# A change to a kernel

A Trainium2 kernel in raw Bass. Each change is traced through the code before it is run; then its result is given, and at the end why.

## The inputs

From the reference program:

~~~python
D_MODEL = 1024
BATCH = 1
SEQ = 512
DEPTH = 2
CHUNK = 64
N_MIXERS = 2
N_A = (DEPTH + 1) // 2
N_B = DEPTH // 2
D_RNN = D_MODEL
RG_BLOCKS = 4
RG_BW = D_RNN // RG_BLOCKS
CONV_W = 4
RG_C = 8.0
SB_HEADS = 16
SB_HEAD_DIM = D_MODEL // SB_HEADS
Q_BLOCK = 128
D_FF = int(math.ceil(8 * D_MODEL / 3 / 256) * 256)
RMS_EPS = 1e-6
GRID_W = 64
HEAD_DIM = 64
BLOCK = 128
A_HEADS = 8
A_KV = 2
B_HEADS = 8
B_KV = 2
WINDOW = 128
C_HEADS = 16
NA_ROWS = 8
NA_COLS = 16
MEM_LEN = 256
M_HEADS = 4
M_HEAD_DIM = 128
MEM_W = M_HEADS * M_HEAD_DIM
REL_BUCKETS = 32
REL_MAX_DIST = 128
ROPE_THETA = 10000.0
EPS = 1e-6
MIX_EVEN = A_HEADS * HEAD_DIM + B_HEADS * HEAD_DIM + MEM_W
MIX_ODD = C_HEADS * HEAD_DIM + MEM_W
SPLIT_EVEN = [A_HEADS * HEAD_DIM, A_KV * HEAD_DIM, A_KV * HEAD_DIM,
              B_HEADS * HEAD_DIM, B_KV * HEAD_DIM, B_KV * HEAD_DIM,
              MEM_W, MIX_EVEN]
IN_EVEN = sum(SPLIT_EVEN)
IN_ODD = sum(SPLIT_ODD)
N_EVEN = (DEPTH + 1) // 2
def setup_inputs(seed=0):
    out = dict(first_inputs(seed))
    for name, value in second_inputs(seed + 1).items():
        if name != "x":
            out[name + "_2"] = value
    return out
def setup_inputs(seed=0):
    import zlib
    import numpy as np
    out = dict(_drawn_inputs(seed))
    spreads = {}
    factors = {'norm_mix_g': 3.058,
     'norm_ffn_g': 2.798,
     'a_b_r': 8.0,
     'a_b_i': 8.0,
     'final_g': 2.829,
     'norm_gain_2': 5.211,
     'mem_norm_gain_2': 8.0,
     'q_norm_a_2': 8.0,
     'k_norm_a_2': 8.0,
     'sink_b_2': 8.0,
     'rel_bias_2': 3.503}
    for name, (base, spread) in spreads.items():
        noise = np.random.default_rng([zlib.crc32(name.encode()), seed]).standard_normal(out[name].shape)
        drawn = base * np.exp(spread * noise) if base else spread * noise
        out[name] = __import__('jax').numpy.asarray(drawn.astype(out[name].dtype))
    for name, factor in factors.items():
        out[name] = (out[name] * factor).astype(out[name].dtype)
    return out
~~~

## The kernel

This version passes the check below. Parts that the changes do not touch are left out, as marked.

~~~python
import math
from contextlib import ExitStack
import numpy as np
import concourse.bass as bass
from concourse import mybir
ACT = mybir.ActivationFunctionType
ALU = mybir.AluOpType
AX = mybir.AxisListType
F32 = mybir.dt.float32
F32R = mybir.dt.float32r
P = 128
S = 512
D = 1024
KD = D // P
# ... lines 15 to 17 left out
DH = 64
MEM = 256
# ... lines 20 to 25 left out
BW = 384
# ... lines 27 to 47 left out
def wait(eng, sem, value):
    if not isinstance(value, int) or value > 0:
        eng.wait_ge(sem, value)
STICK, GQA, WIN, MEMA, NBR = "stick", "gqa", "win", "mem", "nbr"
SEGS = [("stick", STICK, 8), ("gqa", GQA, 4), ("win", WIN, 4), ("mem0", MEMA, 2), ("nbr", NBR, 8), ("mem1", MEMA, 2)]
STEP0, OUT0, IN0, NRM0 = {}, {}, {}, {}
_g = _o = _i = _r = 0
for _s, _kind, _n in SEGS:
    STEP0[_s], OUT0[_s], IN0[_s], NRM0[_s] = _g, _o, _i, _r
# ... lines 57 to 61 left out
Y0 = {"rg": 0, "ffn0": 8, "sb": 30, "ffn1": 38, "even": 60, "odd": 72}
X0 = {n: 8 * i for i, n in enumerate(("rg_out", "down0a", "down0b", "sb_out", "down1a", "down1b", "even_out", "odd_out"))}
NORMS = {n: i for i, n in enumerate(("mem", "mix0", "ffn0", "mix1", "ffn1", "final", "even", "odd", "final2"))}
SQUARES = {n: 8 * (i if i < NORMS["even"] else i - 1) for n, i in NORMS.items()}
ROOTS = {n: max(0, MEM // P + (S // P) * (i - 1)) for n, i in NORMS.items()}
SPLITS = {n: 8 * i for i, n in enumerate(("mem", "mix0", "ffn0", "mix1", "ffn1", "even", "odd"))}
# ... lines 68 to 74 left out
def key_chunks(kind, b):
    if kind == STICK:
        return list(range(b + 1))
    if kind == GQA:
        return list(range(4))
# ... lines 80 to 85 stand in the diff
def program(nc, a):
    with ExitStack() as ctx:
        def sb(name, shape, dt=F32):
            return ctx.enter_context(nc.sbuf_tensor(name, shape, dt))
        def sem(name):
# ... lines 91 to 104 left out
        sq = sb("sq", [P, 2, S])
# ... lines 106 to 113 left out
        ht = sb("ht", [P, 2, S])
# ... lines 115 to 118 left out
        stat = sb("stat", [P, 5, 8])
        scr = sb("scr", [P, 12864])
        blk_mean, swap, below = consts[:, 0, :], consts[:, 1, :], consts[:, 2, :]
        def part(off, n, w):
            return scr[:, off:off + n * w].rearrange("p (n w) -> p n w", n=n)
        memX, memV, memO = part(0, KD, MEM), part(2048, 2, MEM), part(2560, 4, MEM)
        memHh = Yh[:, 8:12, :].rearrange("p a b -> p (a b)").rearrange("p (m s) -> p m s", s=MEM)
        memHl = Yl[:, 8:12, :].rearrange("p a b -> p (a b)").rearrange("p (m s) -> p m s", s=MEM)
        xp, xc, gr, gi = part(0, 2, 516), part(1032, 2, S), part(2056, 2, S), part(3080, 2, S)
        ga, gt, ge, hs, yr = part(4104, 2, S), part(5128, 2, S), part(6152, 2, S), part(7176, 2, S), part(8200, 2, S)
        wri = scr[:, 9224:10248].rearrange("p (g k n) -> p g k n", g=2, k=2)
        a2, lt = part(10248, 2, S), part(11272, 8, 8)
        QT, KT, VT, Vn = part(0, 2, S), part(1024, 2, S), part(2048, 2, S), part(3072, 2, S)
        Pb = part(4096, 4, S)
        PT = part(6144, 2, 4 * S)
        KT2 = part(10240, 2, S)
        ropes = part(11264, 2, S)
        rope_c, rope_s = ropes[:, 0, :], ropes[:, 1, :]
        beta, keep = part(10240, 2, S), part(11264, 2, S)
# ... lines 138 to 144 stand in the diff
        yt, xr = acc, gx
        ps = [ctx.enter_context(nc.psum_tensor(f"ps{i}", [P, S], F32)) for i in range(8)]
        d_memk, d_memv = dram("d_memk", (2, P, 4, MEM)), dram("d_memv", (2, P, 2, S))
        d_rel = dram("d_rel", (8, S))
        w_in = [sem("w_in0"), sem("w_in1")]
# ... lines 150 to 154 left out
        sq_ok, acc_ok = sem("sq_ok"), sem("acc_ok")
# ... lines 156 to 168 left out
        t_s, t_nm, t_e, t_p, t_t, t_pt = (sem(n) for n in ("t_s", "t_nm", "t_e", "t_p", "t_t", "t_pt"))
        t_in, t_nr = sem("t_in"), sem("t_nr")
        t_av = sem("t_av")
        v_tp, v_ok = sem("v_tp"), sem("v_ok")
        sb_ok, yt_ok = sem("sb_ok"), sem("yt_ok")
# ... lines 174 to 178 left out
        em_ok = sem("em_ok")
# ... lines 180 to 182 left out
        def v_col(name, i=0):
            return vec[:, VEC[name] + i:VEC[name] + i + 1]
        @block.sync
        def _(sp):
            def load(u, slot, src):
                wait(sp, w_lo, u - 1)
# ... lines 189 to 207 left out
        def _(pool):
# ... lines 209 to 226 left out
            pool.wait_ge(t_p, STEP0["gqa"])
            pool.wait_ge(t_av, STEP0["gqa"] // 4)
# ... lines 229 to 235 left out
            for i in range(4):
                if i >= 2:
                    pool.wait_ge(sb_ok, 8 * (i - 1))
                for h in range(2):
                    row = bass.AP(d_rel.tensor, (2 * i + h) * S, [[1, P], [1, BW]])
                    pool.dma_start(Ew[:, 2 * (i % 2) + h, :], row).then_inc(ew_in[i % 2], 16)
            def load_mem(layer, seg, n_v):
                pool.wait_ge(t_s, STEP0[seg])
# ... lines 244 to 246 left out
                pool.dma_start(memKa, d_memk[layer]).then_inc(m_in, 16)
                pool.dma_start(memVa, d_memv[layer]).then_inc(m_in, 16)
            load_mem(0, "win", 8 + 8 + 2)
            def load_bias(head, hp):
                for r in range(8):
# ... lines 252 to 279 stand in the diff
            def products(slot, bank, k, kc, rh, rl, n, first_k=0):
                hi, lo = Wh[:, slot, k * P:(k + 1) * P], Wl[:, slot, k * P:(k + 1) * P]
                pe.matmul(bank[:, 0:n], hi, rh[:, k, :], start=(k == 0), stop=False)
                pe.matmul(bank[:, 0:n], hi, rl[:, k, :], start=False, stop=False)
                return pe.matmul(bank[:, 0:n], lo, rh[:, k, :], start=False, stop=(k == kc - 1))
            def unit(u, slot, bank, kc=KD, rh=Hh, rl=Hl, n=S, ready=None, after=None):
                pe.wait_ge(w_lo, u + 1)
                for k in range(kc):
                    if ready:
                        pe.wait_ge(ready[0], ready[1] + k + 1)
                    mm = products(slot, bank, k, kc, rh, rl, n)
                    if k == kc - 1:
                        mm.then_inc(w_used, 1)
# ... lines 293 to 297 left out
            def mean_square(name, n=S, later=False):
                pe.wait_ge(acc_ok, SQUARES[name] + 8)
                if NORMS[name] == 0:
                    pe.wait_ge(c_in, 6 * 16)
                for c in range(n // P):
                    mm = pe.matmul(ps[6][:, c:c + 1], acc[:, c * P:(c + 1) * P], ones[:, 0:1], start=True, stop=True)
                mm.then_inc(ms_ok, 1)
                if not later:
                    spread(name, n)
            def spread(name, n=S, diag=rstd, bank=ps[6]):
                for c in range(n // P):
                    pe.wait_ge(rs_ok, ROOTS[name] + c + 1)
                    mm = pe.matmul(bank[:, c * P:(c + 1) * P], ones[:, :], diag[:, c * P:(c + 1) * P],
                                   start=True, stop=True)
                mm.then_inc(bc_ok, 1)
            def out_proj(name, kc, ybase):
                u0, x0 = UNIT0[name], X0[name]
                wait(pe, x_ok, x0)
                for m in range(2):
                    unit(u0 + m, m, ps[4 + m], kc, Yh, Yl, ready=(y_ok, ybase) if m == 0 else None)
                with pe.Fori(1, 4) as it:
                    for m in range(2):
                        pe.wait_ge(x_ok, 2 * it + (x0 + m - 1))
                        unit(2 * it + (u0 + m), m, ps[4 + m], kc, Yh, Yl)
            def ffn_in(name, chunks, p0, ready):
                u0 = UNIT0[name]
                def chunk(c, par):
                    wait(pe, s_prod, c + (p0 - 1))
# ... lines 326 to 329 left out
                else:
                    wait(pe, s_prod, p0 - 1)
                    first_units(u0, (ps[0], ps[2]), ready)
                chunk(1, 1)
                with pe.Fori(1, chunks // 2) as it:
                    for par in range(2):
                        chunk(2 * it + par, par)
            def transpose_v(vt, n):
                for c in range(n):
# ... lines 339 to 367 stand in the diff
            def values(g, par, h, o):
                pe.wait_ge(t_pt, g + 1)
                wait(pe, yt_ok, o)
                m = 2 * par + h
                for c in range(2):
                    mm = pe.matmul(ps[6][:, :], memVa[:, c, m * P:(m + 1) * P], PT[:, h, c * S:(c + 1) * S],
                                   start=(c == 0), stop=(c == 1), skip_group_check=True)
                mm.then_inc(t_av, 1)
            def values_pair(kind, g, par, o, grp, v_need):
                pe.wait_ge(t_pt, g + 1)
                pe.wait_ge(v_ok, v_need)
                wait(pe, yt_ok, o)
                for c in range(4):
                    q0, q1 = query_range(kind, c)
                    for h in range(2):
                        vb, off = {STICK: (par, h), NBR: (par, h), GQA: (0, grp), WIN: (1, grp)}[kind]
                        mm = pe.matmul(ps[6][64 * h:64 * h + 64, q0:q1],
                                       Vn[:, vb, c * P + 64 * off:c * P + 64 * off + 64], PT[:, h, c * S + q0:c * S + q1],
                                       start=(c == 0), stop=(c == 3), skip_group_check=True)
                        if c == 3:
                            mm.then_inc(t_av, 1)
            def pump(j, nu, u0, t0, slot0):
                for x in range(j * nu, (j + 1) * nu):
# ... lines 391 to 394 left out
                    mm = products((slot0 + q) % 2, ps[(slot0 + q) % 2], k, KD, Hh, Hl, S)
                    if k == 7:
                        mm.then_inc(w_used, 1)
# ... lines 398 to 405 left out
            for i in range(2, 16):
                wait(pe, taken, i - 3)
                unit(i, i % 2, ps[i % 4], KD, memHh, memHl, MEM)
                if i % 8 > 4 or i == 8:
                    nv = i - 5 if i <= 8 else i - 9
                    pe.wait_ge(taken, i)
                    wait(pe, v_ok, nv)
# ... lines 413 to 421 left out
            for n in range(RB):
                for q in range(4):
                    if q < 2:
                        wait(pe, xe_ok, 2 * n + q - 1)
                    else:
                        wait(pe, gs_ok, 2 * n + q - 3)
# ... lines 428 to 432 left out
                wait(pe, ri_ok, 4 * n)
                if n == 0:
                    pe.wait_ge(v_ok, 8)
                for t in range(4):
                    for k in range(2):
                        mm = pe.matmul(ps[4 + t][:, :], wri[:, t // 2, k, (t % 2) * P:(t % 2 + 1) * P], xc[:, k, :],
                                       start=(k == 0), stop=(k == 1))
                    mm.then_inc(ri_mm, 1)
# ... lines 441 to 449 left out
            def pairs8(seg, kind, name, nu, nv0):
                g0, o0, ub, tb = STEP0[seg], OUT0[seg], UNIT0[name], TAKEN0[name]
# ... lines 452 to 454 left out
                def pair(i, par, first, last):
                    n_pump = (0 if kind == STICK else 1) if last else nu
                    for j in range(8):
# ... lines 458 to 461 left out
                        if j == 1:
                            pe.wait_ge(taken, nu * i + (tb + 3))
                            wait(pe, v_ok, i + nv0)
# ... lines 465 to 472 left out
                with pe.Fori(0, 3) as it:
                    pair(2 * it + 1, 1, False, False)
                    pair(2 * it + 2, 0, False, False)
                pair(7, 1, False, True)
                g = g0 + 64
# ... lines 478 to 480 left out
            def mem_heads(seg, name, first_q):
                plain_units(name, first_q, 4)
                pe.wait_ge(taken, TAKEN0[name] + first_q + 4)
                pe.wait_ge(m_in, 32 * (1 if seg == "mem0" else 2))
                g0 = STEP0[seg]
# ... lines 486 to 492 stand in the diff
                            turn(MEMA, g - 2, (j - 2) % 8)
                        if j in (2, 6) and g - 3 >= g0:
                            hd = 2 * i + (j - 6) // 4
                            values(g - 3, hd // 2, hd % 2, OUT0[seg] + hd)
                turn(MEMA, g0 + 14, 6)
                turn(MEMA, g0 + 15, 7)
                values(g0 + 15, 1, 1, OUT0[seg] + 3)
            pairs8("stick", STICK, "sb_qkv", 3, 8)
            out_proj("sb_out", KD, Y0["sb"])
            ffn(1)
            def two_mean_squares():
                mean_square("final", later=True)
                pe.wait_ge(acc2_ok, KD)
                for c in range(4):
                    mm = pe.matmul(ps[7][:, c:c + 1], sg[:, c * P:(c + 1) * P], ones[:, 0:1], start=True, stop=True)
                mm.then_inc(ms_ok, 1)
            ub, tb = UNIT0["even_in"], TAKEN0["even_in"]
            def head_mean(n):
                pe.wait_ge(qs_ok, n)
                for c in range(4):
                    mm = pe.matmul(ps[7][:, 2 * c:2 * c + 2], sq[:, 0, c * P:(c + 1) * P], blk_mean[:, 0:P:DH],
                                   start=True, stop=True)
                mm.then_inc(qa_ms, 1)
            def head_spread(r):
                pe.wait_ge(qa_rs, r + 1)
                for c in range(4):
                    mm = pe.matmul(ps[7][:, c * P:(c + 1) * P], rstd[:, c * P:(c + 1) * P], ident[:, :],
                                   start=True, stop=True)
                mm.then_inc(qa_bc, 1)
            def swap_halves(r):
                pe.wait_ge(qa_qn, r + 1)
                pe.matmul(ps[7][:, :], swap, ht[:, 0, :], start=True, stop=True).then_inc(qa_sw, 1)
# ... lines 525 to 582 left out
        def _(act):
            def split(u, slot, kc):
# ... lines 585 to 587 left out
                wait(act, w_used, u - 1)
                act.activation(Wh[:, slot, 0:kc * P], Wr[:, slot, 0:kc * P], ACT.Copy).then_inc(w_hi, 1)
            def square(norm, m, src, n=S):
                wait(act, acc_ok, SQUARES[norm] + m - 1)
                act.activation(sq[:, m % 2, 0:n], src, ACT.Square).then_inc(sq_ok, 1)
# ... lines 593 to 596 left out
            def row_scale(norm, dst=rt, bank=ps[6], n=S):
                act.wait_ge(bc_ok, NORMS[norm] + 1)
                act.activation(dst[:, 0:n], bank[:, 0:n], ACT.Copy).then_inc(r_ok, 1)
            def chunk_hi(dst, src, gain):
                act.activation(dst, src, ACT.Copy, scale=gain).then_inc(hh_ok, 1)
            def out_proj(name, norm):
                u0, x0 = UNIT0[name], X0[name]
                for m in range(KD):
# ... lines 605 to 607 left out
                    if norm:
# ... lines 609 to 615 left out
                        if norm == "final":
                            wait(act, acc2_ok, m - 1)
                            act.activation(ht[:, m % 2, :], X[:, m, :], ACT.Square, scale=v_col("final", m)).then_inc(sg2_ok, 1)
            def ffn_in(name, chunks, p0, ybase, begun=False):
                u0 = UNIT0[name]
                def body(c, par, kc0, kc1):
                    split(2 * c + u0, 0, kc0)
                    act.wait_ge(s_gate, c + p0)
                    act.activation(sq[:, par, :], sq[:, par, :], ACT.Silu).then_inc(s_silu, 1)
                    split(2 * c + (u0 + 1), 1, kc1)
                    act.wait_ge(s_prod, c + p0)
                    act.activation(Yh[:, c - 1, :], ht[:, par, :], ACT.Copy).then_inc(yh_ok, 1)
                body(1, 0, 0 if begun else KD, KD)
                with act.Fori(1, chunks // 2) as it:
                    for par in range(2):
                        body(2 * it + par, 1 - par, KD, KD)
                body(chunks, 1, kc_of(u0 + 2 * chunks), kc_of(u0 + 2 * chunks + 1))
            def ffn(layer, norm):
                p0, y0 = 22 * layer, Y0[f"ffn{layer}"]
                root(f"ffn{layer}")
                split(UNIT0[f"gu{layer}a"] + 2, 0, KD)
                row_scale(f"ffn{layer}")
                ffn_in(f"gu{layer}a", FFA, p0, y0, True)
                out_proj(f"down{layer}a", None)
# ... lines 640 to 646 stand in the diff
                    wait(act, t_p, g - 1)
                    act.activation(beta[:, j % 2, 0:width], bank[:, 0:width], ACT.Sigmoid, scale=DH ** -0.5)
                    act.activation(keep[:, j % 2, 0:width], bank[:, 0:width], ACT.Sigmoid, scale=-DH ** -0.5)\
                        .then_inc(t_e, 1)
# ... lines 651 to 657 stand in the diff
                else:
                    wait(act, t_t, g - 3)
                    act.activation(Pb[:, x, 0:width], bank[:, 0:width], ACT.Exp, bias=stat[:, 1, j:j + 1],
# ... lines 661 to 670 stand in the diff
                act.activation(Yh[:, chunk, :], yt[:, :], ACT.Copy).then_inc(yh_ok, 1)
            def copy_v(nv, par):
                act.wait_ge(v_tp, nv)
                act.activation(Vn[:, par, :], ps[7][:, :], ACT.Copy).then_inc(v_ok, 1)
            split(0, 0, KD)
# ... lines 676 to 678 left out
            for m in range(KD):
                chunk_hi(memHh[:, m, :], memX[:, m, :], v_col("memg", m))
                square("mem", m, memX[:, m, :], MEM)
            root("mem", MEM)
            split(2, 0, KD)
            row_scale("mem", rm, n=MEM)
            def store_v(i):
                act.wait_ge(v_tp, (i - 3) if i < 8 else (i - 7))
                wait(act, m_st[i % 4], 16 * (i // 4))
                act.activation(memO[:, i % 4, :], ps[7][:, 0:MEM], ACT.Copy).then_inc(v_ok, 1)
# ... lines 689 to 705 left out
            act.activation(lt[:, 1, :], lt[:, 0, :], ACT.Exp, scale=-1.0).then_inc(lam_e, 1)
# ... lines 707 to 713 left out
            def rg_decay(n):
                act.wait_ge(ri_ok, 4 * n + 4)
                act.wait_ge(lam_ok, 2)
                for q in range(2):
                    act.activation(ga[:, q, :], gr[:, q, :], ACT.Exp, scale=lt[:, 6, 2 * n + q:2 * n + q + 1]).then_inc(a_ok, 1)
# ... lines 719 to 723 left out
            for n in range(RB):
# ... lines 725 to 734 left out
                for t in range(4):
                    act.wait_ge(ri_mm, 4 * n + t + 1)
                    act.activation((gr, gi)[t // 2][:, t % 2, :], ps[4 + t][:, :], ACT.Sigmoid,
                                   bias=v_col(("b_r", "b_i")[t // 2], 2 * n + t % 2)).then_inc(ri_ok, 1)
# ... lines 739 to 742 left out
            def take(tag, t, o=0):
                if tag == "gate":
                    act.wait_ge(taken, t)
                    wait(act, yt_ok, o)
                    act.activation(sg[:, :], gx[:, :], ACT.Tanh).then_inc(th_ok, 1)
                elif tag in ("ka", "qa"):
                    act.wait_ge(taken, t)
                    act.activation(sq[:, 0, :], sq[:, 1, :], ACT.Square).then_inc(qs_ok, 1)
            def pairs8(seg, kind, name, nu, nv0, tags, y0):
                g0, o0, ub, tb = STEP0[seg], OUT0[seg], UNIT0[name], TAKEN0[name]
                norm = "mix1" if kind == STICK else "odd"
# ... lines 754 to 756 left out
                split(ub + 3, 1, KD)
                def pair(i, par, first, last):
                    n_pump = (0 if kind == STICK else 1) if last else nu
                    for j in range(8):
                        g = 8 * i + (g0 + j)
# ... lines 762 to 769 stand in the diff
                        if j == 3 and not first:
                            y_hi(i + (o0 - 1), i - 1)
                        if last and kind == STICK and j == 0:
                            split(ub + 25, 1, KD)
                        for q in range(n_pump):
# ... lines 775 to 780 left out
                with act.Fori(0, 3) as it:
                    pair(2 * it + 1, 1, False, False)
                    pair(2 * it + 2, 0, False, False)
                pair(7, 1, False, True)
                g = g0 + 64
                copy_t(kind, g - 2, 6)
                copy_t(kind, g - 1, 7)
            def mem_heads(seg, name, first_q, y0):
                g0, o0 = STEP0[seg], OUT0[seg]
# ... lines 790 to 794 left out
                for i in range(2):
                    for j in range(8):
                        g = g0 + 8 * i + j
                        exps(MEMA, g, j)
                        if g - 2 >= g0:
                            jj = (j - 2) % 8
                            if jj % 4 == 0:
                                act.wait_ge(t_av, (g - 2) // 4 - 1)
# ... lines 803 to 824 left out
            def head_root(r):
                act.wait_ge(qa_ms, r + 1)
                act.activation(root_col[:, 0, :], ps[7][:, 0:8], ACT.Sqrt, bias=v_col("eps")).then_inc(qa_std, 1)
            ub, tb = UNIT0["even_in"], TAKEN0["even_in"]
            split(ub + 2, 0, KD)
            row_scale("final", bank=ps[7])
# ... lines 831 to 836 left out
            for i in range(8):
                kind = GQA if i < 4 else WIN
                first, nu = EVEN_PUMP[i]
                o = OUT0["gqa"] + i
                for j in range(8):
                    g = STEP0["gqa"] + 8 * i + j
# ... lines 843 to 850 stand in the diff
                    if i == 4 and j == 1:
                        copy_v(18, 1)
                    if i < 3 and j == 4:
                        head_root(i + 2)
                    if j == 3 and i > 0:
# ... lines 856 to 862 left out
            g = STEP0["mem0"]
            copy_t(WIN, g - 2, 6)
            copy_t(WIN, g - 1, 7)
# ... lines 866 to 868 left out
            out_proj("even_out", "odd")
# ... lines 870 to 876 left out
        def _(dve):
# ... lines 878 to 883 left out
            def add_square(norm, m, n=S):
                base = SQUARES[norm] + m
                dve.wait_ge(sq_ok, base + 1)
                if m == 0:
                    dve.tensor_copy(acc[:, 0:n], sq[:, 0, 0:n]).then_inc(acc_ok, 1)
                else:
                    dve.wait_ge(acc_ok, base)
                    dve.tensor_tensor(acc[:, 0:n], acc[:, 0:n], sq[:, m % 2, 0:n], ALU.add).then_inc(acc_ok, 1)
            def add_scaled(m):
                dve.wait_ge(sg2_ok, m + 1)
                if m == 0:
                    dve.tensor_copy(sg[:, :], ht[:, 0, :]).then_inc(acc2_ok, 1)
                else:
                    dve.wait_ge(acc2_ok, m)
                    dve.tensor_tensor(sg[:, :], sg[:, :], ht[:, m % 2, :], ALU.add).then_inc(acc2_ok, 1)
# ... lines 899 to 905 left out
            def chunk_lo(dst, src, gain, hi, count):
                dve.wait_ge(hh_ok, count)
                dve.scalar_tensor_tensor(dst, src, gain, hi.bitcast(F32), ALU.mult, ALU.subtract).then_inc(h_ok, 1)
# ... lines 909 to 922 left out
            def out_proj(name, nrm):
                u0, x0 = UNIT0[name], X0[name]
                for m in range(KD):
                    dve.wait_ge(w_used, u0 + m + 1)
                    if name in DOWNS:
                        wait(dve, x_ok, x0 + m)
# ... lines 929 to 936 left out
            def ffn_in(name, chunks, p0, y0, begun=False):
                u0 = UNIT0[name]
                def body(c, par, kc0, kc1):
                    dve.wait_ge(w_used, 2 * c + (u0 - 1))
                    dve.tensor_tensor(sq[:, par, :], ps[par][:, :], rt[:, :], ALU.mult).then_inc(s_gate, 1)
# ... lines 942 to 944 left out
                    wait(dve, y_ok, c + (y0 - 2))
                    dve.tensor_tensor(ht[:, par, :], sq[:, par, :], ps[2 + par][:, :], ALU.mult).then_inc(s_prod, 1)
                    split(2 * c + (u0 + 1), 1, kc1)
                    dve.wait_ge(yh_ok, c + y0)
                    dve.tensor_tensor(Yl[:, c - 1, :], ht[:, par, :], Yh[:, c - 1, :].bitcast(F32), ALU.subtract)\
                        .then_inc(y_ok, 1)
                body(1, 0, 0 if begun else KD, KD)
                with dve.Fori(1, chunks // 2) as it:
                    for par in range(2):
                        body(2 * it + par, 1 - par, KD, KD)
                body(chunks, 1, kc_of(u0 + 2 * chunks), kc_of(u0 + 2 * chunks + 1))
            def ffn(layer, nrm):
                p0, y0 = 22 * layer, Y0[f"ffn{layer}"]
                inverse_root(f"ffn{layer}")
                split(UNIT0[f"gu{layer}a"] + 2, 0, KD)
                dve.wait_ge(r_ok, SCALES[f"ffn{layer}"])
                ffn_in(f"gu{layer}a", FFA, p0, y0, True)
# ... lines 962 to 969 stand in the diff
                if kind == STICK:
                    dve.wait_ge(t_e, g + 1)
                    dve.tensor_tensor(beta[:, j % 2, w - P:w], beta[:, j % 2, w - P:w], below, ALU.mult).then_inc(t_in, 1)
                    wait(dve, t_p, g)
                    dve.tensor_tensor_scan(rest[:, S - w:S][:, ::-1], keep[:, j % 2, 0:w][:, ::-1],
                                           tri_free[:, S - w:S][:, ::-1], 1.0, ALU.mult, ALU.max).then_inc(t_in, 1)
                    wait(dve, t_t, g - 3)
                    dve.wait_ge(t_in, inner + 2)
                    dve.tensor_tensor(Pb[:, x, 0:w], beta[:, j % 2, 0:w], rest[:, S - w + 1:S + 1], ALU.mult).then_inc(t_p, 1)
                    return
                dve.wait_ge(t_s, g + 1)
                src = bank[:, 0:w]
                if kind in (WIN, NBR):
                    wait(dve, t_t, g - 3)
# ... lines 984 to 1001 stand in the diff
                dve.tensor_scalar(stat[:, 1, j:j + 1], stat[:, 0, j:j + 1], -scale, None, ALU.mult).then_inc(t_nm, 1)
# ... lines 1003 to 1009 stand in the diff
                if kind == WIN:
                    dve.tensor_tensor(stat[:, 2, j:j + 1], stat[:, 2, j:j + 1], stat[:, 4, j:j + 1], ALU.add).then_inc(t_nr, 1)
                    dve.wait_ge(t_nr, inner + 1)
                dve.reciprocal(stat[:, 3, j:j + 1], stat[:, 2, j:j + 1]).then_inc(t_nr, 1)
                dve.wait_ge(t_nr, inner + n_in)
                dve.tensor_scalar(Pb[:, j % 4, 0:w], Pb[:, j % 4, 0:w], stat[:, 3, j:j + 1], None, ALU.mult).then_inc(t_p, 1)
            def mixed(kind, heads_done, gate_t, y_done):
                dve.wait_ge(t_av, heads_done)
                wait(dve, y_ok, y_done)
# ... lines 1019 to 1022 left out
                if kind == NBR:
# ... lines 1024 to 1026 left out
                elif kind == WIN:
# ... lines 1028 to 1048 left out
            for i in range(16):
                dve.wait_ge(w_used, i + 1)
                if i % 8 < 4:
                    wait(dve, m_st[i % 4], 16 * (i // 4))
                    dve.tensor_tensor(memO[:, i % 4, :], ps[i % 4][:, 0:MEM], rm[:, :], ALU.mult).then_inc(taken, 1)
                else:
                    wait(dve, v_tp, i - 5 if i < 8 else i - 9)
                    dve.tensor_tensor(memV[:, i % 2, :], ps[i % 4][:, 0:MEM], rm[:, :], ALU.mult).then_inc(taken, 1)
# ... lines 1057 to 1089 left out
            def conv(n, q):
# ... lines 1091 to 1093 left out
                wait(dve, ri_mm, 4 * n)
# ... lines 1095 to 1108 left out
            def rg_scan(n):
# ... lines 1110 to 1113 left out
                wait(dve, yr_ok, 2 * n)
                wait(dve, y_ok, 2 * n)
# ... lines 1116 to 1120 left out
            for n in range(RB):
# ... lines 1122 to 1126 left out
                for q in range(2):
                    dve.wait_ge(w_used, u0 + 4 * n + q + 3)
                    wait(dve, yr_ok, 2 * n)
# ... lines 1130 to 1140 left out
            def take(tag, u, slot, par=0, prior=0):
                dve.wait_ge(w_used, u + 1)
                bank = ps[slot][:, :]
                if tag == "gate":
                    wait(dve, sg_ok, prior)
                    dve.scalar_tensor_tensor(gx[:, :], bank, 0.5, rt[:, :], ALU.mult, ALU.mult).then_inc(taken, 1)
                elif tag in ("q", "k", "v"):
                    dst = {"q": QT, "k": KT, "v": VT}[tag][:, par, :]
                    dve.tensor_tensor(dst, bank, rt[:, :], ALU.mult).then_inc(taken, 1)
# ... lines 1150 to 1162 left out
                elif tag == "kb":
                    for grp in range(2):
                        rows = slice(64 * grp, 64 * grp + 64)
                        for h in range(2):
                            ins = dve.tensor_tensor(KT2[64 * h:64 * h + 64, grp, :], ps[slot][rows, :], rt[rows, :], ALU.mult)
                    ins.then_inc(taken, 1)
                elif tag in ("ka", "qa"):
                    wait(dve, qa_qn, prior)
                    dve.tensor_tensor(sq[:, 1, :], bank, rt[:, :], ALU.mult).then_inc(taken, 1)
            def pairs8(seg, kind, name, nu, y0, tags):
                g0, o0, ub, tb = STEP0[seg], OUT0[seg], UNIT0[name], TAKEN0[name]
                norm = "mix1" if kind == STICK else "odd"
# ... lines 1175 to 1177 left out
                take(tags[0], ub, 0)
                take(tags[1], ub + 1, 1)
                split(ub + 3, 1, KD)
                take(tags[2], ub + 2, 0)
                def pair(i, par, first, last):
# ... lines 1183 to 1191 stand in the diff
                            mixed(kind, 2 * i + g0 // 4, None if kind == STICK else nu * i + (tb + 3), i + (y0 - 1))
                        if j == 4 and not first:
                            y_lo(i - 1, i + y0)
                        if last and kind == STICK and j == 0:
                            split(ub + 25, 1, KD)
# ... lines 1197 to 1203 left out
                with dve.Fori(0, 3) as it:
                    pair(2 * it + 1, 1, False, False)
                    pair(2 * it + 2, 0, False, False)
                pair(7, 1, False, True)
                after_exp(seg, kind, g0 + 63, 7)
            def mem_heads(seg, name, first_q, y0):
                g0, o0, ub = STEP0[seg], OUT0[seg], UNIT0[name]
                for q in range(4):
                    u = ub + first_q + q
                    dve.wait_ge(w_used, u + 1)
                    dve.tensor_tensor((QT, KT2)[q // 2][:, q % 2, :], ps[u % 2][:, :], rt[:, :], ALU.mult).then_inc(taken, 1)
# ... lines 1215 to 1270 left out
            def normalize(r, gain):
                dve.wait_ge(qa_bc, r + 1)
                dve.scalar_tensor_tensor(ht[:, 0, :], sq[:, 1, :], v_col(gain), ps[7][:, :], ALU.mult, ALU.mult).then_inc(qa_qn, 1)
            def rotate(r, par):
# ... lines 1275 to 1277 left out
                dve.tensor_tensor(ht[:, 1, :], ht[:, 0, :], rope_c, ALU.mult).then_inc(qa_t, 1)
# ... lines 1279 to 1281 left out
                if r:
                    dve.tensor_tensor(QT[:, par, :], ht[:, 1, :], rstd[:, :], ALU.add).then_inc(q_ok, 1)
# ... lines 1284 to 1308 left out
            for i in range(8):
                kind = GQA if i < 4 else WIN
                seg = kind
# ... lines 1312 to 1352 left out
def tables():
# ... lines 1354 to 1377 left out
    for g, lo, hi in ((0, 16, 48), (1, 0, 48), (3, 0, 32)):
        cq = 16 * g + 15 - (np.arange(P) % 16)[:, None]
        ck = 16 * g + np.arange(lo, hi)[None, :] - 16
        cs = np.clip(cq - 8, 0, 48)
# ... lines 1382 to 1384 left out
def kernel(**inputs):
# ... lines 1386 to 1403 left out
    odd = [0, 8, 16]
# ... lines 1405 to 1445 left out
~~~

## The check

Each version is built for the chip and then run in the instruction-level simulator with its race detector on. The run must end, and the outputs must be finite and agree with the reference within bounds. A version can fail by a data race, a semaphore race, a deadlock, NaN or inf, wrong values, a read of memory that it has not written, or a refusal by the build. The simulator fills memory that was never written with NaN and refuses most reads of bytes that still belong to an earlier tile. The race detector takes semaphore waits and drains, with what follows from them, as order. Queue order serves between TensorE's matmuls and transposes, except in the row-tile case below; on another engine it does not order a compute instruction's write after an earlier compute instruction's read, whatever the distance. It also counts as data races, when nothing orders them, two engines on one PSUM bank and 32-partition quadrant, reads included; two matmuls from different row tiles of one tiling mode into one bank and quadrant; and two Pool instructions in which different Q7 cores both read or both write the same 16 partitions, the cores being counted from each operand's start partition. A wait on an engine's compute instruction covers its earlier compute instructions. Most reads of SBUF or PSUM bytes last written under another tensor's name are refused, padding included.

## Change 1, to the kernel above

~~~diff
--- before.py
+++ after.py
@@ -80,6 +80,8 @@
     if kind == MEMA:
         return [0, 1]
     return [c for c in (b - 1, b, b + 1) if 0 <= c < 4]
+def head_block(kind, j):
+    return (j // 4, j % 4) if kind == MEMA else (j % 2, j // 2)
 def query_range(kind, c):
     blocks = [b for b in range(4) if c in key_chunks(kind, b)]
     return blocks[0] * P, (blocks[-1] + 1) * P
@@ -138,7 +140,9 @@
         rest = scr[:, 12288:12288 + S + 1]
         Ew = part(11264, 4, BW)
         En = part(10240, 2, BW)
-        Em = part(10240 + 2 * BW, 2, 8 * 112)
+        Em0 = part(10240 + 2 * BW, 2, 8 * 112)
+        Em = [[Em0[:, 0, :], Em0[:, 1, :]], [sq.rearrange("p a b -> p (a b)")[:, 0:8 * 112],
+                                             ht.rearrange("p a b -> p (a b)")[:, 0:8 * 112]]]
         memKa, memVa = part(1024, 4, MEM), part(2048, 2, S)
         onehot, rel = PT[0:32, 0, 0:S], PT[0:32, 0, S:S + 8]
         band, relv = PT[0:8, 0, 2 * S:3 * S], PT[0:8, 0, 3 * S:4 * S]
@@ -252,28 +256,32 @@
                     rows = bass.AP(a["rpb"].tensor, head * (15 * RPW) + r * RPW, [[1, 16], [RPW, 8], [1, 48]])
                     pool.dma_start(En[16 * r:16 * r + 16, hp, :].rearrange("p (k c) -> p k c", k=8), rows)\
                         .then_inc(en_in[hp], 16)
-            def mask_bias(i, hp):
+            def mask_bias(i, hp, par):
                 pool.wait_ge(en_in[hp], 128 * i + 128)
-                pool.wait_ge(sb_ok, 8 * i + (28 + 4 * hp))
+                pool.wait_ge(sb_ok, 8 * i + (23 + hp))
                 e3 = En[:, hp, :].rearrange("p (k c) -> p k c", k=8)
                 for lo, hi, off in ((16, 48, 0), (0, 48, 32), (0, 32, 80)):
                     w = hi - lo
                     n = w // 16
-                    pool.tensor_tensor(Em[:, hp, 8 * off:8 * (off + w)].rearrange("p (n k c) -> p n k c", n=n, k=8),
+                    pool.tensor_tensor(Em[par][hp][:, 8 * off:8 * (off + w)].rearrange("p (n k c) -> p n k c", n=n, k=8),
                                        e3[:, :, lo:hi].rearrange("p k (n c) -> p n k c", n=n),
                                        nmask[:, off:off + w].rearrange("p (n c) -> p n c", n=n).unsqueeze(2)
                                        .to_broadcast([P, n, 8, 16]), ALU.add).then_inc(em_ok, 1)
+            def next_bias(i, par):
+                for hp in range(2):
+                    pool.wait_ge(em_ok, 6 * i + (3 * hp - 3))
+                    load_bias(2 * i + hp, hp)
+                    mask_bias(i, hp, par)
             pool.wait_ge(sb_ok, 32)
             pool.wait_ge(t_s, STEP0["nbr"])
             for hp in range(2):
                 load_bias(hp, hp)
             for hp in range(2):
-                mask_bias(0, hp)
-            with pool.Fori(1, 8) as i:
-                for hp in range(2):
-                    pool.wait_ge(em_ok, 6 * i + (3 * hp - 3))
-                    load_bias(2 * i + hp, hp)
-                    mask_bias(i, hp)
+                mask_bias(0, hp, 0)
+            with pool.Fori(0, 3) as it:
+                next_bias(2 * it + 1, 1)
+                next_bias(2 * it + 2, 0)
+            next_bias(7, 1)
             load_mem(1, "mem1", 8 + 8 + 2 + 8)
         @block.tensor
         def _(pe):
@@ -339,29 +347,33 @@
                     mm = pe.transpose(ps[7][:, c * P:(c + 1) * P], vt[:, c * P:(c + 1) * P], ident[:, :])
                 mm.then_inc(v_tp, 1)
             def scores(kind, g, par, j, grp=0):
-                h, b = j // 4, j % 4
-                lo, hi = 64 * h, 64 * h + 64
-                bank = ps[2 + j % 2]
+                if j % 2:
+                    return
+                b = j // 2
                 if kind == WIN and g >= STEP0["win"] + 2:
-                    pe.wait_ge(sb_ok, g - STEP0["win"] - 1)
+                    pe.wait_ge(sb_ok, g - STEP0["win"])
                 else:
-                    wait(pe, t_e, g - 1)
+                    wait(pe, t_e, g)
                 cs = key_chunks(kind, b)
                 k0, k1 = cs[0] * P, (cs[-1] + 1) * P
-                if kind in (STICK, NBR):
-                    lhs, rhs, out = QT[lo:hi, par, :], KT[lo:hi, par, k0:k1], bank[:, 0:k1 - k0]
-                elif kind == GQA:
-                    lhs, rhs, out = QT[lo:hi, par, :], KT[lo:hi, grp, :], bank[:, :]
-                elif kind == WIN:
-                    lhs, rhs, out = QT[lo:hi, par, :], KT2[lo:hi, grp, k0:k1], bank[:, 0:k1 - k0]
-                else:
-                    m = 2 * par + h
-                    lhs, rhs, out = (QT, KT2)[par][:, h, :], memKa[:, m, :], bank[:, 0:MEM]
-                pe.matmul(out, lhs[:, b * P:(b + 1) * P], rhs, start=True, stop=True).then_inc(t_s, 1)
+                cuts = (k0, k0 + 256, k1) if k1 - k0 == S else (k0, k1)
+                for c0, c1 in zip(cuts, cuts[1:]):
+                    for h in range(2):
+                        lo, hi = 64 * h, 64 * h + 64
+                        keys = {GQA: KT[lo:hi, grp, c0:c1], WIN: KT2[lo:hi, grp, c0:c1]}.get(kind, KT[lo:hi, par, c0:c1])
+                        mm = pe.matmul(ps[2 + h][:, c0 - k0:c1 - k0], QT[lo:hi, par, b * P:(b + 1) * P], keys,
+                                       start=True, stop=True)
+                        if c1 == k1:
+                            mm.then_inc(t_s, 1)
+            def mem_scores(g, par, j):
+                h, b = head_block(MEMA, j)
+                wait(pe, t_e, g - 1)
+                pe.matmul(ps[2 + j % 2][:, 0:MEM], (QT, KT2)[par][:, h, b * P:(b + 1) * P], memKa[:, 2 * par + h, :],
+                          start=True, stop=True).then_inc(t_s, 1)
             def turn(kind, g, j):
                 pe.wait_ge(t_p, g + 1)
                 wait(pe, t_pt, g - 1)
-                cs = key_chunks(kind, j % 4)
+                cs = key_chunks(kind, head_block(kind, j)[1])
                 for n in range(len(cs)):
                     mm = pe.transpose(ps[4 + j % 2][:, n * P:(n + 1) * P], Pb[:, j % 4, n * P:(n + 1) * P], ident[:, :])
                 mm.then_inc(t_t, 1)
@@ -486,7 +498,7 @@
                 for i in range(2):
                     for j in range(8):
                         g = g0 + 8 * i + j
-                        scores(MEMA, g, i, j)
+                        mem_scores(g, i, j)
                         q = first_q + 4 + 2 * i
                         pump(j, 2, UNIT0[name] + q, TAKEN0[name] + q, q % 2)
                         if g - 2 >= g0:
@@ -640,7 +652,8 @@
                 ffn_in(f"gu{layer}b", FFB, p0 + FFA, y0 + FFA)
                 out_proj(f"down{layer}b", norm)
             def exps(kind, g, j, i=0):
-                width = P * len(key_chunks(kind, j % 4))
+                h, b = head_block(kind, j)
+                width = P * len(key_chunks(kind, b))
                 bank, x = ps[2 + j % 2], j % 4
                 if kind == STICK:
                     act.wait_ge(t_s, g + 1)
@@ -651,7 +664,7 @@
                     return
                 act.wait_ge(t_nm, g + (1 - STEP0["gqa"]))
                 if kind == WIN:
-                    act.activation(stat[:, 4, j:j + 1], v_col("sink", 2 * i + j // 4), ACT.Exp, bias=stat[:, 1, j:j + 1])
+                    act.activation(stat[:, 4, j:j + 1], v_col("sink", 2 * i + h), ACT.Exp, bias=stat[:, 1, j:j + 1])
                 if kind in (WIN, NBR):
                     act.activation(Pb[:, x, 0:width], Pb[:, x, 0:width], ACT.Exp, bias=stat[:, 1, j:j + 1],
                                    accum_out=stat[:, 2, j:j + 1]).then_inc(t_e, 1)
@@ -661,10 +674,11 @@
                                    scale=DH ** -0.5 if kind == GQA else P ** -0.5,
                                    accum_out=stat[:, 2, j:j + 1]).then_inc(t_e, 1)
             def copy_t(kind, g, j):
-                cs = key_chunks(kind, j % 4)
-                b, n = j % 4, len(cs)
+                h, b = head_block(kind, j)
+                cs = key_chunks(kind, b)
+                n = len(cs)
                 act.wait_ge(t_t, g + 1)
-                act.activation(PT[:, j // 4, :].rearrange("p (c q) -> p c q", c=4)[:, cs[0]:cs[0] + n, b * P:(b + 1) * P],
+                act.activation(PT[:, h, :].rearrange("p (c q) -> p c q", c=4)[:, cs[0]:cs[0] + n, b * P:(b + 1) * P],
                                ps[4 + j % 2][:, 0:n * P].rearrange("p (c q) -> p c q", c=n), ACT.Copy).then_inc(t_pt, 1)
             def y_hi(o, chunk):
                 act.wait_ge(yt_ok, o + 1)
@@ -762,8 +776,8 @@
                         exps(kind, g, j)
                         if not (first and j < 2):
                             jj = (j - 2) % 8
-                            if jj % 4 == 0:
-                                wait(act, t_av, 2 * i + (g0 // 4 + jj // 4 - 1))
+                            if jj < 2:
+                                wait(act, t_av, 2 * i + (g0 // 4 + jj - 1))
                             copy_t(kind, g - 2, jj)
                         if j == 1:
                             copy_v(i + (nv0 + 1), par)
@@ -843,8 +857,8 @@
                     exps(kind, g, j, i - 4)
                     if i > 0 or j >= 2:
                         jj = (j - 2) % 8
-                        if jj % 4 == 0:
-                            act.wait_ge(t_av, (g - 2) // 4 - 1)
+                        if jj < 2:
+                            act.wait_ge(t_av, (g - 2) // 8 * 2 + jj - 1)
                         if i == 0 and j == 2:
                             act.wait_ge(rel_st, 16)
                         copy_t(kind if j >= 2 else (GQA if i <= 4 else WIN), g - 2, jj)
@@ -962,8 +976,9 @@
                 out_proj(f"down{layer}a", None)
                 ffn_in(f"gu{layer}b", FFB, p0 + FFA, y0 + FFA)
                 out_proj(f"down{layer}b", nrm)
-            def before_exp(seg, kind, g, j, i=0):
-                bank, x, b = ps[2 + j % 2], j % 4, j % 4
+            def before_exp(seg, kind, g, j, i=0, par=0):
+                h, b = head_block(kind, j)
+                bank, x = ps[2 + j % 2], j % 4
                 w = P * len(key_chunks(kind, b))
                 n_in = 2 if kind == STICK else 1
                 inner = IN0[seg] + (g - STEP0[seg]) * n_in
@@ -984,18 +999,18 @@
                     if kind == WIN:
                         sb_n = g - STEP0["win"]
                         off = {0: P}.get(b, 0)
-                        bias = Ew[:, 2 * (i % 2) + j // 4, off:off + w]
+                        bias = Ew[:, 2 * (i % 2) + h, off:off + w]
                     else:
                         sb_n = g - STEP0["nbr"] + 32
                         off = (0, 32, 32, 80)[b]
-                        bias = Em[:, j // 4, 8 * off:8 * off + w]
+                        bias = Em[par][h][:, 8 * off:8 * off + w]
                     dve.scalar_tensor_tensor(Pb[:, x, 0:w], src, DH ** -0.5, bias, ALU.mult, ALU.add).then_inc(sb_ok, 1)
                     dve.wait_ge(sb_ok, sb_n + 1)
                     src = Pb[:, x, 0:w]
                 dve.tensor_reduce(stat[:, 0, j:j + 1], src, AX.X, ALU.max).then_inc(t_in, 1)
                 dve.wait_ge(t_in, inner + 1)
                 if kind == WIN:
-                    dve.tensor_scalar(stat[:, 1, j:j + 1], stat[:, 0, j:j + 1], v_col("sink", 2 * i + j // 4), -1.0,
+                    dve.tensor_scalar(stat[:, 1, j:j + 1], stat[:, 0, j:j + 1], v_col("sink", 2 * i + h), -1.0,
                                       ALU.max, ALU.mult).then_inc(t_nm, 1)
                     return
                 scale = {GQA: DH ** -0.5, MEMA: P ** -0.5}.get(kind, 1.0)
@@ -1003,7 +1018,7 @@
             def after_exp(seg, kind, g, j):
                 if kind == STICK:
                     return
-                w = P * len(key_chunks(kind, j % 4))
+                w = P * len(key_chunks(kind, head_block(kind, j)[1]))
                 n_in = 2 if kind == WIN else 1
                 inner = NRM0[seg] + (g - STEP0[seg]) * n_in
                 dve.wait_ge(t_e, g + 1)
@@ -1183,9 +1198,9 @@
                     n_pump = (0 if kind == STICK else 1) if last else nu
                     for j in range(8):
                         g = 8 * i + (g0 + j)
-                        if kind == NBR and j % 4 == 0:
-                            dve.wait_ge(em_ok, 6 * i + (3 + 3 * (j // 4)))
-                        before_exp(seg, kind, g, j)
+                        if kind == NBR and j < 2:
+                            dve.wait_ge(em_ok, 6 * i + (3 + 3 * j))
+                        before_exp(seg, kind, g, j, par=par)
                         if not (first and j == 0):
                             after_exp(seg, kind, g - 1, (j - 1) % 8)
                         if j == 3 and not first:
~~~

### Trace

1. The hunks, in order.
 - `head_block` is new: MEMA keeps (j//4, j%4), and other kinds take (j%2, j//2).
 - `Em` becomes two pairs. `Em[0]` is the old scratch region. `Em[1]` is the first 896 elements of flattened `sq` and of flattened `ht`.
 - `mask_bias` gains `par`, and its `sb_ok` wait becomes 8*i + 23 + hp. `next_bias` is new, with a Fori(0, 3) and a tail.
 - `scores` issues two heads at even j into ps[2] and ps[3], with waits moved by one. `mem_scores` is new, and `turn` takes its block from `head_block`.
 - `exps`, `copy_t`, `before_exp` and `after_exp` use h and b. The `t_av` waits move to jj < 2.
 - The DVE `em_ok` wait moves to j < 2.

2. Step bases. `SEGS` has 8, 4, 4, 2, 8, 2 groups of 8 steps each. STEP0 is therefore stick 0, gqa 64, win 96, mem0 128, nbr 144, mem1 208. `g0 + 64` after stick and nbr agrees, as does `turn(MEMA, g0 + 15, 7)`.

3. Do the paired scores overwrite a bank still being read? At even j, `wait(pe, t_e, g)` means that steps 0..g-1 have been exponentiated, so both banks are free.
 - Stick, g=0: no wait is needed.
 - Stick, g=2: t_e >= 2.
 - Stick, g=62: t_e >= 62.
 - WIN at g=96 waits t_e >= 96, covering the last GQA reads. At g=98 it waits sb_ok >= 2, both bias adds of steps 96 and 97, which are the only readers of a WIN bank. At g=126 it waits sb_ok >= 30.
 - `mem_scores` at g=128 needs bank 2, last read at step 126, and waits t_e >= 127.
 The banks are closed.

4. Do row tiles share a bank? Head 0 uses rows 0:64 and writes ps[2]; head 1 uses rows 64:128 and writes ps[3]. Each stays in its own bank for all these kinds. For GQA, `cuts` is (0, 256, 512) and each part starts with start=True. The Trainium skill's PSUM page says `first_mm` clears bits and not data, so the first 256 columns survive. `t_s` rises once per head, on the last cut, giving two per pair of steps. Matmuls complete in program order by the skill's TensorE page, so `t_s >= g + 1` for step g is head 0 and then head 1.

5. Does `scores` at g waiting for step g-1 close a cycle? Outside stick, `exps(g-1)` needs `before_exp(g-1)`; in stick it needs only its scores and t_p >= g-2. Its Pb slot needs t_t >= g-4, which means turns through g-5, and the PE issued those before step g. ACT first passes `copy_t(g-4)`, whose turn the PE issued in step g-2. No cycle shows. The `values_pair` call inside `pairs8` is in lines left out, so its exact place cannot be read.

6. PT reuse. In pair i, `copy_t` with jj=0 waits t_av >= 2i + g0/4 - 1, which is head 0 of pair i-1. With jj=1 it waits one more, which is head 1. For stick i=1 these are 1 and 2. In the even loop at g=106, (104//8)*2 + 0 - 1 = 25; with g0=96 and i=1 the pair formula gives 2 + 24 - 1 = 25. Later blocks write the same halves, already free. Closed.

7. Bias counts. `em_ok` rises 3 per head. DVE at j=0 waits 6i+3 and at j=1 waits 6i+6, matching head 0 and then head 1. Fori(0, 3) covers i = 1..6 and the tail covers 7; odd i uses par 1 and even i uses par 0. The DVE passes par 1 for pairs 1, 3, 5, 7.

8. Reuse within the bias buffers. Pair i reuses the buffer of pair i-2. Head hp's last step there is j = 6 + hp, so the needed count is 32 + 8(i-2) + 7 + hp = 8i + 23 + hp. For i=2 that is 39 and 40, for i=7 it is 79 and 80. Those are right. En is reloaded only after em_ok >= 6i + 3hp - 3: at i=1 that is 3 and 6, so the previous read of the En slot is done.

9. For i=1, who owned `sq` and `ht` before? The formula gives sb_ok >= 31 and 32. WIN alone produces 32, and the pool already passed `pool.wait_ge(sb_ok, 32)`. The wait therefore says nothing about the odd layer having begun. The remaining gates of the first write to `Em[1][0]`, behind that wait, are these:
 - `pool.wait_ge(t_s, STEP0["nbr"])`, i.e. t_s >= 144, the last mem0 score matmul;
 - `em_ok >= 3`, the pool's own first mask;
 - `en_in[0] >= 256`, two rounds of eight loads issued by the pool, and ahead of it `en_in[1] >= 128`, one round.
 `load_bias` and `mask_bias` are printed whole and hold no other wait.

10. What uses `sq` after the last mem0 score? ACT runs `out_proj("even_out", "odd")` after mem0. With a norm, the squares go through `square`, which writes `sq[:, m % 2, 0:n]`; SQUARES["odd"] and the `mean_square` wait on acc_ok >= SQUARES + 8 account for eight of them. The call is inside left-out lines, but `add_square` reads `sq[:, m % 2, 0:n]` and NORMS["odd"] needs such sums. For n=512, slot 0 is flattened 0..511 and slot 1 is 512..1023. `Em[1][0]` covers 0..895, so it overlaps both.

11. Is there an order in either direction? `square` waits only on acc_ok, and the DVE add only on sq_ok and acc_ok. The printed em_ok waits on DVE stand inside the NBR pairs, after this projection. On the other side, t_s=144 precedes the mem0 exponentials and the whole of even_out, so it cannot order the pool after those squares. The old wait at i=1, 36, required NBR steps, but it guarded only scratch memory. No printed line joins the two. The pool write to `sq` and the ACT write or DVE read of `sq` are unordered; if the pool is early, the pair-1 bias is also overwritten.

12. `ht` at the same moment: the extra squares into `ht` are under `norm == "final"`, and `normalize` and `rotate` belong to the earlier even query and key work. No printed overlap appears there. Operands are otherwise legal: Pool reads and writes SBUF only, and 896 elements fit in 1024.

13. Weighing: the score pairing, PT and count changes hold where printed. The first odd-parity bias write into `sq` lacks any order against the even_out squares, and this is true on every schedule. The detector should report it as a data race before values are compared; wrong values rank second.

Verdict before the run: it fails with a data race (chance of passing: 6 in 100).

### Result

The version failed with a data race.

~~~text
RaceCondition: Single-core race (core 0)
WRITE(sq) without proper synchronization with prior op WRITE(sq) which is Pool instruction #77, but this WRITE is only synchronized with Pool instructions through #4.
Prior Instruction I-723 :  PL TensorTensor wait:S[sb_ok]>=R[Pool_tmp_720] out=[dt.float32@sq_set:[[1024, 128], [1, 256]]] in=[dt.float32@scr_set+10256:[[12864, 128], [16, 2], [48, 8], [1, 16]], dt.float32@nmask_set:[[112, 128], [16, 2], [0, 8], [1, 16]]] op=AluOpType.add  update:S[em_ok]++1
Current Instruction I-9360 : ACT Activation wait:S[acc_ok]>=47 out=[dt.float32@sq_set:[[1024, 128], [1, 512]]] in=[dt.float32@X_set:[[4096, 128], [1, 512]], 0, 1, 0] func=ActivationFunctionType.Square  update:S[sq_ok]++1
~~~

## Trying a fix

Step 11 found it. Pool instruction #77, `I-723`, is the par 1 `mask_bias` write into `sq`; `I-9360` is the ACT `square` for "odd", m = 0, whose `acc_ok` wait is 48 + 0 - 1 = 47. The pool lacks a wait for the eighth "odd" sum, `acc_ok` 56.

~~~diff
--- before.py
+++ after.py
@@ -279,4 +279,5 @@
             for hp in range(2):
                 mask_bias(0, hp, 0)
+            pool.wait_ge(acc_ok, SQUARES["odd"] + 8)
             with pool.Fori(0, 3) as it:
                 next_bias(2 * it + 1, 1)
~~~

Each DVE add waits for its ACT square, so `acc_ok` 56 puts all eight writes and reads of `sq` before `Em[1]`, and the earlier DVE work on `ht` too. Pair 0 uses `Em[0]`, and its masks precede the wait, so no cycle shows. The "final2" squares come after the NBR steps that consume the bias. The remaining risk is a use of `sq` or `ht` in left-out NBR lines, or a later fault not yet reached; both seem unlikely. Chance of passing: 87 in 100.

The patched version passed the check.

The run confirms that the wait closes the race and that no other fault or deadlock follows in the simulator; the patched version was not run on a chip. It cures the fault and keeps the paired scores and both bias buffers. It also holds back pair 1's loads into `En`, which touch neither `sq` nor `ht`; a wait inside `mask_bias`, for par 1 only, would leave the first of them free. No run tested the other hunks alone.

## Why change 1 failed

A wait on `t_s`, `sb_ok`, `em_ok` or `en_in` orders a write only behind what those counts imply, and none of them, at the values waited for before the first write to `Em[1][0]`, implies that the even_out squares and sums on those bytes have finished. The rule comes from the message and the code; the Trainium skill's overview calls unsynchronised access to the same memory a real hazard. Before the change `Em` lay wholly in `scr`, so the even_out squares could not meet it. A chip could get a bias overwritten by squares, or a damaged sum of squares (not run).

The trace in hindsight. The forecast before the run was right. Steps 9 to 11 decided it: they listed the gates on the first odd-parity write and found none tied to the even_out squares. Step 11 is false in "t_s=144 precedes the mem0 exponentials": the last mem0 score, at g = 143, waits t_e >= 142, so the exponentials of steps 128 to 141 are already done; only the last two may follow. The finding stands, since even_out still comes later. The result settles that the left-out call does square into `sq` at that point, which step 10 inferred from `square` and the counts. Step 5 left the place of `values_pair` open; the patched version shows that no deadlock arose in its run.

To carry over. When a buffer is laid over one that an earlier phase uses, check that the first write is ordered, by its own wait or by what earlier waits imply, after that phase's last read and last write of those bytes; a wait formula fitted to steady reuse may be met before it on the first trip.
